# A change to a kernel

A Trainium2 kernel in raw Bass. Each change is traced through the code before it is run; then its result is given, and at the end why.

## The inputs

From the reference program:

~~~python
D_MODEL = 1024
BATCH = 1
SEQ = 512
DEPTH = 2
CTX_LEN = 256
GRID_W = 64
D_MIX = D_MODEL
W_ATTN = D_MIX // 4
W_FOURIER = D_MIX // 4
W_CONV = D_MIX // 4
W_POOL = D_MIX // 4
HEAD_DIM = 64
N_Q_HEADS = W_ATTN // HEAD_DIM
N_KV_HEADS = 2
Q_PER_KV = N_Q_HEADS // N_KV_HEADS
N_FOURIER_HEADS = 4
FOURIER_HEAD_DIM = W_FOURIER // N_FOURIER_HEADS
CONV_WIDTH = 31
POOL_WINDOWS = (2, 4, 8, 16)
POOL_GROUP = W_POOL // len(POOL_WINDOWS)
D_FF = -(-(8 * D_MODEL) // (3 * 256)) * 256
ROPE_THETA = 10000.0
Q_BLOCK = 128
EPS = 1e-6
ATTN_SCALE = HEAD_DIM ** -0.5
OFF_Q = 0
OFF_K = OFF_Q + N_Q_HEADS * HEAD_DIM
OFF_V = OFF_K + N_KV_HEADS * HEAD_DIM
OFF_F = OFF_V + N_KV_HEADS * HEAD_DIM
OFF_C = OFF_F + W_FOURIER
OFF_P = OFF_C + 2 * W_CONV
D_IN = OFF_P + W_POOL
RET_HEADS = 8
RET_DK = 64
RET_DV = 128
RET_CHUNK = 128
CONV_W = 1024
CONV_K = 3
MLA_HEADS = 8
MLA_NOPE = 128
MLA_ROPE = 64
MLA_DV = 128
Q_LORA = 384
KV_LORA = 256
ATTN_BLOCK = 128
ROPE_BASE = 10000.0
def setup_inputs(seed=0):
    out = dict(first_inputs(seed))
    for name, value in second_inputs(seed + 1).items():
        if name != "x":
            out[name + "_2"] = value
    return out
def setup_inputs(seed=0):
    import zlib
    import numpy as np
    out = dict(_drawn_inputs(seed))
    spreads = {}
    factors = {'g_norm1': 3.294,
     'q_norm_g': 8.0,
     'k_norm_g': 8.0,
     'conv_dw_b': 4.54,
     'conv_ln_g': 6.771,
     'conv_ln_b': 6.039,
     'pool_scale': 5.072,
     'post_norm_2': 3.716,
     'even_conv_b_2': 30.727,
     'ret_gn_2': 6.412,
     'q_a_norm_2': 8.0,
     'kv_a_norm_2': 4.925}
    for name, (base, spread) in spreads.items():
        noise = np.random.default_rng([zlib.crc32(name.encode()), seed]).standard_normal(out[name].shape)
        drawn = base * np.exp(spread * noise) if base else spread * noise
        out[name] = __import__('jax').numpy.asarray(drawn.astype(out[name].dtype))
    for name, factor in factors.items():
        out[name] = (out[name] * factor).astype(out[name].dtype)
    return out
~~~

## The kernel

This version passes the check below. Parts that the changes do not touch are left out, as marked.

~~~python
from contextlib import ExitStack
import numpy as np
import concourse.bass as bass
from concourse import mybir
F32 = mybir.dt.float32
F32R = mybir.dt.float32r
I32 = mybir.dt.int32
ALU = mybir.AluOpType
ACT = mybir.ActivationFunctionType
AX = mybir.AxisListType
P = 128
NX, NC = 512, 256
NT = NX + NC
DC = 8
FH = 11
EPS = 1e-6
RAW = 4
# ... lines 18 to 21 left out
SEGS = [(0, NX), (NX, NC)]
# ... lines 23 to 28 left out
        self.name, self.kc, self.n, self.j0, self.at = name, kc, n, j0, at
# ... lines 30 to 44 left out
GEMMS = plan()
GEMM = {g.name: g for g in GEMMS}
# ... lines 47 to 81 left out
def wait(eng, sem, value):
    if isinstance(value, int) and value <= 0:
        return
    eng.wait_ge(sem, value)
def build_program(nc, d):
    stack = ExitStack()
    with stack:
# ... lines 89 to 92 left out
        def sb(name, width, dt=F32):
# ... lines 94 to 97 left out
        X = Xf[:, :].rearrange("p (c t) -> p c t", c=DC)
# ... lines 99 to 114 left out
        def pa(name):
            a, w = PAR[name]
            return par[:, a:a + w]
# ... lines 118 to 140 left out
        W = [sb(f"work{s}", NT) for s in range(8)]
# ... lines 142 to 149 left out
        fsilu, fh = sb("ffn_silu", NT), sb("ffn_h", NT)
        endB = top[0]
        phase()
        QK = sb("ret_qk", 8 * NX)[:, :].rearrange("p (c t) -> p c t", c=8)
        VE = sb("ret_v", 4 * 1024)[:, :].rearrange("p (b f) -> p b f", b=4)
# ... lines 155 to 157 left out
        Y = at("layer_y", 8 * NX, F32, region + 16 * NX * 4)[:, :].rearrange("p (c t) -> p c t", c=8)
# ... lines 159 to 173 left out
        LAT = at("latent", 5 * NX, F32, region + 8 * NX * 4)[:, :].rearrange("p (c t) -> p c t", c=5)
        WL = [at(f"work_latent{s}", NX, F32, region + s * NX * 4) for s in range(8)]
        WY = [at(f"work_out{s}", NX, F32, region + (8 + s) * NX * 4) for s in range(8)]
        Y2 = at("layer_y2", 8 * NX, F32, region)[:, :].rearrange("p (c t) -> p c t", c=8)
# ... lines 178 to 181 left out
        G = [ps("prod0", 1024), ps("prod1", 1024)]
        M0, M1, MM = ps("misc0", 1024), ps("misc1", 512), ps("misc2", 512)
        SUMS = 1000
        def sem(name):
            return stack.enter_context(nc.semaphore(name))
        raw_landed = [sem(f"raw_landed{s}") for s in range(RAW)]
        hi_ready, lo_ready = sem("hi_ready"), sem("lo_ready")
        panel_done = sem("panel_done")
        bank_free = [sem("bank_free0"), sem("bank_free1")]
        mod_step, afac_ready, c_ready, c_landed = sem("mod_step"), sem("afac_ready"), sem("c_ready"), sem("c_landed")
        half_landed = [sem("half_landed0"), sem("half_landed1")]
# ... lines 193 to 198 stand in the diff
        conv_tick, dve_step, act_step = sem("conv_tick"), sem("dve_step"), sem("act_step")
        ft_ready, ft_copied, dft_landed, dft_used, fy_copied = (
            sem("ft_ready"), sem("ft_copied"), [sem("dft_landed0"), sem("dft_landed1")], sem("dft_used"), sem("fy_copied"))
        mp_ready, rb_ready, turned, turn_copied = sem("mp_ready"), sem("rb_ready"), sem("turned"), sem("turn_copied")
        qk_normed, rot_ready, rope_done = sem("qk_normed"), sem("rot_ready"), sem("rope_done")
        scores_ready, negmax_ready, exp_done = sem("scores_ready"), sem("negmax_ready"), sem("exp_done")
        probs_ready, probsT_ready, probsT_copied, pv_done = (
            sem("probs_ready"), sem("probsT_ready"), sem("probsT_copied"), sem("pv_done"))
        gated = sem("gated")
        ln_sum, ln_centered, ln_scaled, ln_act, pool_ready = (
            sem("ln_sum"), sem("ln_centered"), sem("ln_scaled"), sem("ln_act"), sem("pool_ready"))
        h_hi, h_lo = sem("h_hi"), sem("h_lo")
        decay_landed, ret_scores, ret_masked, ret_pv, ret_copied, ret_normed = (
            [sem("decay_landed0"), sem("decay_landed1")], sem("ret_scores"), sem("ret_masked"), sem("ret_pv"), sem("ret_copied"), sem("ret_normed"))
        ce_tick, trig = sem("ce_tick"), sem("trig")
# ... lines 214 to 227 left out
        def freed(eng, j):
            wait(eng, bank_free[j % 2], j // 2 + 1)
        def last(name):
            return GEMM[name].j0 + GEMM[name].n - 1
# ... lines 232 to 251 left out
        def _(sp):
# ... lines 253 to 261 left out
            def panels(name, first=0, stop=None):
                g = GEMM[name]
                def body(i, u):
# ... lines 265 to 272 left out
                    else:
                        wait(sp, lo_ready, j - RAW + 1)
# ... lines 275 to 278 left out
            sp.dma_start(X[:, :, :], d["xt"]).then_inc(x_landed, 16)
# ... lines 280 to 291 left out
            for c in range(DC):
                sp.wait_ge(resid_ready, DC + c + 1)
                sp.dma_start(d["out"][:, c, :], X[:, c, 0:NX]).then_inc(out_landed, 16)
            sp.wait_ge(out_landed, 16 * DC)
        @block.gpsimd
        def _(pool):
            for g in GEMMS:
# ... lines 299 to 301 left out
                    pool.wait_ge(hi_ready, j + 1)
                    nc.gpsimd.tensor_tensor(wlo[b][:, 0:w], raw[slot][:, 0:w], whi[b][:, 0:w].bitcast(F32),
                                            ALU.subtract).then_inc(lo_ready, 1)
# ... lines 305 to 311 stand in the diff
                def body(i, u):
                    j, b, used, _, _ = where(g, i, u)
                    p = 4 * i + u
                    pe.wait_ge(lo_ready, j + 1)
                    wait(pe, bank_free[b], used)
                    first = isinstance(p, int) and p == 0
                    tw = width(p) if callable(width) else width
                    segs = [s for s in SEGS if s[0] < tw]
                    for k in range(g.kc):
                        if first:
                            wait(pe, operand_lo, ready - g.kc + k + 1)
                        for q, (w, a) in enumerate(((whi, xh(k)), (whi, xl(k)), (wlo, xh(k)))):
                            for t0, tn in segs:
                                mm = pe.matmul(G[b][:, t0:t0 + tn], w[b][:, k * P:(k + 1) * P], a[:, t0:t0 + tn],
                                               start=(k == 0 and q == 0), stop=(k == g.kc - 1 and q == 2))
                    mm.then_inc(panel_done, 1)
# ... lines 328 to 343 stand in the diff
                    n["sq"] += 1
                pe.wait_ge(rs_ready, n["inst"] + 1)
                r = sq_tiles[2 + n["inst"] % 2]
                for tb in range(nb):
                    mm = pe.transpose(M0[:, tb * P:(tb + 1) * P], r[:, tb * P:(tb + 1) * P], ident)
                mm.then_inc(rb_ready, 1)
                n["inst"] += 1
            def turn(src, nb, free):
                free()
                half = 512 * (n["turn"] % 2) if nb == 4 else 0
                for tb in range(nb):
                    mm = pe.transpose(M0[:, half + tb * P:half + (tb + 1) * P], src[:, tb * P:(tb + 1) * P], ident)
                mm.then_inc(turned, 1)
                n["turn"] += 1
            def small_product(weights, source, segs, kc, m):
                wait(pe, operand_lo, n["op"])
                for k in range(kc):
                    for s, (t0, tn) in enumerate(segs):
                        mm = pe.matmul(M0[:, t0:t0 + tn], weights(k, m), source(k, s), start=(k == 0), stop=(k == kc - 1))
                mm.then_inc(mp_ready, 1)
                n["op"] += 1
            def rotate(chunk, perm):
                wait(pe, rope_done, n["rope"])
# ... lines 367 to 369 left out
            def attention(units, score, value, out, keys_tiles, ops_free):
                ends = head_ends(units)
                base = n["unit"]
                def scores(i):
# ... lines 374 to 376 left out
                    mm.then_inc(scores_ready, 1)
                def turn(i):
                    pe.wait_ge(probs_ready, base + i + 1)
                    wait(pe, probsT_copied, base + i)
                    for kb in range(units[i][3] // P):
                        mm = pe.transpose(M0[:, kb * P:(kb + 1) * P], keys_tiles[0][i % 2][:, kb * P:(kb + 1) * P], ident)
                    mm.then_inc(probsT_ready, 1)
                def weigh(i):
# ... lines 385 to 387 left out
                    if first:
                        done = sum(1 for e in ends if e < i)
                        wait(pe, operand_lo, n["op"] + done - ops_free + 1)
                    o = out(h, q0)
                    for kb in range(nk // P):
                        mm = pe.matmul(o, value(h, k0 // P + kb), keys_tiles[1][i % 2][:, kb * P:(kb + 1) * P],
                                       start=(kb == 0), stop=(kb == nk // P - 1))
                    mm.then_inc(pv_done, 1)
                scores(0)
                for i in range(len(units)):
                    if i + 1 < len(units):
                        scores(i + 1)
                    turn(i)
# ... lines 401 to 403 left out
                n["unit"] += len(units)
                n["op"] += len(ends)
# ... lines 406 to 412 stand in the diff
                freed(pe, g.j0 + 7)
                pe.wait_ge(small_landed, 16 * (l + 1))
                freed(pe, g.j0 + 12)
                turn(W[5], NT // P, lambda: None)
                pe.wait_ge(turn_copied, n["turn"])
                nb = width // P
                fb = 6 * l
                for tb in range(nb):
                    wait(pe, ft_copied, fb + tb - 1)
                    for c in range(2):
                        mm = pe.matmul(M0[:, 512 * (tb % 2) + 256 * c:512 * (tb % 2) + 256 * c + 256],
                                       PR[:, c, tb * P:(tb + 1) * P], dftd, start=True, stop=True)
                    mm.then_inc(ft_ready, 1)
                freed(pe, g.j0 + g.n - 1)
                freed(pe, g.j0 + g.n - 2)
                for tb in range(nb):
                    pe.wait_ge(ft_copied, fb + tb + 1)
                    pe.wait_ge(dft_landed[tb % 2], 16 * ((fb + tb) // 2 + 1))
                    t0, tn = SEGS[tb // 4]
                    lastb = tb == 3 or tb == 5
                    for c in range(2):
                        for q in range(2):
                            mm = pe.matmul(G[c][:, t0:t0 + tn], ftok[:, tb * 512 + c * 256 + q * P:tb * 512 + c * 256 + (q + 1) * P],
                                           dft[tb % 2][:, q * tn:(q + 1) * tn], start=(tb in (0, 4) and q == 0),
                                           stop=(lastb and q == 1))
                    mm.then_inc(dft_used, 1)
# ... lines 439 to 442 left out
                wait(pe, operand_lo, n["op"])
# ... lines 444 to 448 left out
                pe.wait_ge(rope_done, n["rope"])
# ... lines 450 to 460 left out
                wait(pe, operand_lo, n["op"])
                pe.wait_ge(conv_tick, CONV * (2 * len(segs)) + (CONV * 4 if l else 0))
                for c in range(2):
                    for t0, tn in segs:
                        mm = pe.matmul(M0[:, t0:t0 + tn], ones, acc[:, c, t0:t0 + tn], start=(c == 0), stop=(c == 1))
                mm.then_inc(ln_sum, 1)
                rms(2, width, W)
                pe.wait_ge(ln_act, 2 * (l + 1))
                for m in range(2):
                    small_product(lambda k, m: wpw[:, k, m * P:(m + 1) * P], lambda k, s: acc[:, k, segs[s][0]:segs[s][0] + segs[s][1]],
                                  segs, 2, m)
                pe.wait_ge(pool_ready, 2 * (l + 1))
# ... lines 473 to 485 stand in the diff
                freed(pe, j)
                turn((vfD if name == "ov" else vfE)[j % 2], NX // P, lambda: wait(pe, turn_copied, n["turn"] - 1))
            def ev_after(p):
                if p >= 1:
                    turn_value("ev", GEMM["ev"].j0 + p - 1)
                rotate(QK[:, p, :], co("perm2"))
            big("ev", xh, xl, NX, ready=n["op"], after=ev_after)
            turn_value("ev", last("ev"))
            pe.wait_ge(turn_copied, n["turn"])
            pe.wait_ge(rope_done, n["rope"])
            def ret_score(h):
                part = slice(64 * (h % 2), 64 * (h % 2) + 64)
                wait(pe, ret_masked, h - 1)
                for jb, c0, cn in RET_AT:
                    o = G[h % 2][:, c0:c0 + cn] if c0 < 1024 else M0[:, 512 * (h % 2):512 * (h % 2) + cn]
                    mm = pe.matmul(o, QK[part, 4 + h // 2, jb * P:(jb + 1) * P], QK[part, h // 2, jb * P:NX],
                                   start=True, stop=True)
                mm.then_inc(ret_scores, 1)
            ret_score(0)
            for h in range(8):
# ... lines 506 to 508 left out
                wait(pe, ret_copied, h - 1)
                o = (M1, MM)[h % 2]
                for q, (jb, c0, cn) in enumerate(RET_AT):
                    mm = pe.matmul(o[:, jb * P:NX], VE[:, jb, h * P:(h + 1) * P], scT[h % 2][:, c0:c0 + cn],
                                   start=(q == 0), stop=(q == 3))
                mm.then_inc(ret_pv, 1)
            for h in range(8):
                rms(1, NX, W, free=lambda: wait(pe, ret_normed, h))
            big("eg", xh, xl, NX, ready=n["op"])
            n["op"] += 8
            big("eout0", lambda k: MH[:, k, :], lambda k: ML[:, k, :], NX, ready=n["op"])
# ... lines 520 to 527 stand in the diff
            rms(3, NX, WL)
            rms(2, NX, WL, free=lambda: pe.wait_ge(t_ready, 8 * DC + 3))
            n["op"] += 5
            rotate(kr[:, 0:NX], co("perm2"))
            big("oq", xh, xl, NX, ready=n["op"] - 2)
            for c in range(4):
                freed(pe, GEMM["oq"].j0 + 8 + c)
                rotate(QR[:, 2 * c:2 * c + 2, :], co("perm2"))
            big("ok", lambda k: XH[:, 3 + k, :], lambda k: XL[:, 3 + k, :], NX, ready=n["op"])
            big("ov", lambda k: XH[:, 3 + k, :], lambda k: XL[:, 3 + k, :], NX, ready=n["op"],
                after=lambda p: turn_value("ov", GEMM["ov"].j0 + p - 1) if p else None)
            turn_value("ov", last("ov"))
            pe.wait_ge(turn_copied, n["turn"])
            pe.wait_ge(rope_done, n["rope"])
            def score2(unit, o):
                h, q0, _, nk = unit
                part = slice(64 * (h % 2), 64 * (h % 2) + 64)
                yield pe.matmul(o[:, 0:nk], QN[:, h, q0:q0 + P], KN[:, h, 0:nk], start=True, stop=False)
                piece = QR[part, 2 * (h // 2) + q0 // 256, q0 % 256:q0 % 256 + P]
                yield pe.matmul(o[:, 0:nk], piece, kr[part, 0:nk], start=False, stop=True)
# ... lines 548 to 557 stand in the diff
                    return
                w = KC_OF[j_static] * P
                act.wait_ge(raw_landed[j_static % RAW], 16 * (rnd + 1))
                nc.scalar.activation(whi[j_static % 2][:, 0:w], raw[j_static % RAW][:, 0:w], ACT.Copy).then_inc(hi_ready, 1)
            def stage(name, evac=None, after=None):
                g = GEMM[name]
                def body(i, u):
                    j, b, _, _, _ = where(g, i, u)
                    act.wait_ge(panel_done, j + 1)
                    if evac is not None:
                        evac(i, u, G[b], bank_free[b])
                    js = g.j0 + u + (4 * i if isinstance(i, int) else 4)
                    high(js + 2, (g.j0 + u + 2) // RAW + i + ring_shift(js + 2))
                    if after is not None:
                        after(i, u)
                each_panel(act, g, body)
            def rms(sources, width, Wt, ready):
                for c, src in enumerate(sources):
                    ready(c)
# ... lines 577 to 582 stand in the diff
                k, a = heads * width // P, 12 * (n["inst"] % 2)
                nc.scalar.activation(rootT[:, a:a + k], M0[:, SUMS:SUMS + k], ACT.Sqrt, bias=eps,
                                     scale=1.0 / dim).then_inc(sd_ready, 1)
                n["inst"] += 1
            def high_operand(dst, src, scale=None):
                if scale is None:
                    nc.scalar.activation(dst, src, ACT.Copy).then_inc(operand_hi, 1)
# ... lines 590 to 597 stand in the diff
                    n["t"] += 1
                    for s, (t0, tn) in enumerate([s for s in SEGS if s[0] < width]):
                        m = 2 * ((24 if which else 0) + c) + s
                        ins = nc.scalar.activation(XH[:, c, t0:t0 + tn], W[4 + c % 4][:, t0:t0 + tn], ACT.Identity,
# ... lines 602 to 609 stand in the diff
                    n["t"] += 1
                    high_operand(XH[:, dst + c, 0:NX], Wt[6 + c % 2][:, 0:NX])
            def mix_out(dst, width, scale=None):
                act.wait_ge(mp_ready, n["mp"] + 1)
                n["mp"] += 1
                high_operand(dst[:, 0:width], M0[:, 0:width], scale)
            def attention(units, scale, tiles, finish):
                ends = head_ends(units)
                base = n["unit"]
                def exps(i):
                    nk = units[i][3]
                    act.wait_ge(negmax_ready, base + i + 1)
                    wait(act, probsT_ready, base + i - 1 if i >= 2 else base)
# ... lines 623 to 625 left out
                def copies(i):
                    nk = units[i][3]
                    act.wait_ge(probsT_ready, base + i + 1)
                    wait(act, pv_done, base + i - 1 if i >= 2 else base)
                    nc.scalar.activation(tiles[1][i % 2][:, 0:nk], M0[:, 0:nk], ACT.Copy).then_inc(probsT_copied, 1)
# ... lines 631 to 642 left out
                n["unit"] += len(units)
# ... lines 644 to 646 left out
            high(0, ring_shift(0))
            high(1, ring_shift(0))
            act.wait_ge(x_landed, 16)
# ... lines 650 to 660 stand in the diff
                def win_out(i, u, src, free, l=l, segs=segs):
                    p = 4 * i + u
                    tw = win_width(l, p)
                    if p in (0, 2):
                        if p == 2:
                            freed(act, GEMM[f"win{l}"].j0 + 1)
# ... lines 667 to 676 left out
                    ins.then_inc(free, 1)
                stage(f"win{l}", win_out)
                n["turn"] += 1
                act.wait_ge(turned, n["turn"])
                nc.scalar.activation(vtok[:, 0:NT], M0[:, 0:NT], ACT.Copy).then_inc(turn_copied, 1)
                nb, fb = width // P, 6 * l
                for tb in range(2):
                    act.dma_start(dft[tb][:, 0:1024], d["dftx"][tb]).then_inc(dft_landed[tb % 2], 16)
                for tb in range(nb):
                    act.wait_ge(ft_ready, fb + tb + 1)
                    nc.scalar.activation(ftok[:, tb * 512:(tb + 1) * 512], M0[:, 512 * (tb % 2):512 * (tb % 2) + 512],
                                         ACT.Copy).then_inc(ft_copied, 1)
                for tb in range(2, nb):
                    act.wait_ge(dft_used, fb + tb - 1)
                    if tb < 4:
                        act.dma_start(dft[tb % 2][:, 0:1024], d["dftx"][tb]).then_inc(dft_landed[tb % 2], 16)
                    else:
                        act.dma_start(dft[tb % 2][:, 0:512], d["dftc"][tb - 4]).then_inc(dft_landed[tb % 2], 16)
# ... lines 695 to 710 left out
                for c in range(2):
                    act.wait_ge(ln_scaled, 2 * l + c + 1)
                    nc.scalar.activation(acc[:, c, 0:width], acc[:, c, 0:width], ACT.Silu, scale=pa(f"lng{l}")[:, c:c + 1],
                                         bias=pa(f"lnb{l}")[:, c:c + 1]).then_inc(ln_act, 1)
                for m in range(2):
# ... lines 716 to 723 stand in the diff
                        if u % 2 == 0:
                            wait(act, bank_free[(g.j0 + u - 1) % 2], (g.j0 + u - 1) // 2 + 2 * i + 1)
                            nc.scalar.activation(fsilu[:, 0:width], src[:, 0:width], ACT.Silu).then_inc(free, 1)
                    def hidden(i, u, g=g):
                        if u % 2:
                            _, b, used, _, _ = where(g, i, u)
                            act.wait_ge(bank_free[b], used + 1)
                            nc.scalar.activation(HH[:, 2 * i + u // 2, 0:width], fh[:, 0:width], ACT.Copy).then_inc(h_hi, 1)
                    def mod_load(i, u, base, count):
                        if isinstance(i, int) and 4 * i + u >= count:
                            return
                        wait(act, mod_step, 4 * (MOD_ALL + base + 4 * i + u))
                        for q in range(2):
                            act.dma_start(mod_half[q][:, :], d["wmod"][MOD_ALL + base + 4 * i + u, :, q * NX:(q + 1) * NX]
                                          ).then_inc(half_landed[q], 16)
                    def hidden_and_mod(i, u, hidden=hidden, half=half):
                        if l == 0:
# ... lines 741 to 752 stand in the diff
            stage("eqk", lambda i, u, src, free: nc.scalar.activation(QK[:, 4 * i + u, :], src[:, 0:NX], ACT.Copy).then_inc(free, 1))
            for h in range(2):
                act.dma_start(decay[h][:, :], d["decay"][h]).then_inc(decay_landed[h], 16)
            def value_stage(name, tiles, dst):
                def out(i, u, src, free):
                    nc.scalar.activation(tiles[(GEMM[name].j0 + u) % 2][:, 0:NX], src[:, 0:NX], ACT.Copy).then_inc(free, 1)
                def by_token(p):
                    act.wait_ge(turned, n["turn"] + 1)
# ... lines 761 to 773 left out
            for h in range(8):
                rms([RT[:, h, :]], NX, W, lambda _: act.wait_ge(ret_copied, 8))
                root(NX, 128)
            def eg_out(i, u, src, free):
                wait(act, t_ready, n["t"] - 1)
                nc.scalar.activation(W[4 + u % 2][:, 0:NX], src[:, 0:NX], ACT.Silu).then_inc(free, 1)
# ... lines 780 to 786 left out
            def ce_out(i, u, src, free):
                if u == 3:
                    wait(act, t_ready, t0 + i)
                    nc.scalar.activation(ce_s[:, 0:NX], src[:, 0:NX], ACT.Silu).then_inc(free, 1)
            def ce_high(i, u):
                if u == 3:
                    act.wait_ge(t_ready, t0 + i + 1)
                    nc.scalar.activation(MH[:, i, :], ce_z[:, 0:NX], ACT.Copy).then_inc(operand_hi, 1)
# ... lines 795 to 811 stand in the diff
                    nc.scalar.activation(QN[:, p, :], src[:, 0:NX], ACT.Copy).then_inc(free, 1)
                else:
                    nc.scalar.activation(QR[:, 2 * (p - 8):2 * (p - 8) + 2, :],
                                         src[:, 0:NX].rearrange("p (a t) -> p a t", a=2), ACT.Copy).then_inc(free, 1)
            act.wait_ge(operand_lo, n["op"])
            stage("oq", oq_out)
            stage("ok", lambda i, u, src, free: nc.scalar.activation(KN[:, 4 * i + u, :], src[:, 0:NX], ACT.Copy).then_inc(free, 1))
            act.wait_ge(rope_done, 8 + 8 + 5)
            value_stage("ov", vfD, VO)
            gates = [0]
            def finish2(h, q0, qn):
                gates[0] += 1
# ... lines 824 to 839 stand in the diff
                r = rootT[:, a:a + k]
                wait(dve, rb_ready, n["inst"] - 1)
                link(nc.vector.reciprocal(r, r))
                nc.vector.tensor_copy(Wt[2 + n["inst"] % 2][:, 0:width].rearrange("p (k f) -> p k f", k=k),
                                      r.unsqueeze(2).broadcast_to([P, k, P // heads])).then_inc(rs_ready, 1)
                n["inst"] += 1
                dve.wait_ge(rb_ready, n["inst"])
# ... lines 847 to 855 left out
            def norm_mod(l, which, width):
                r = invert(width, W)
                ws = [s for s in SEGS if s[0] < width]
                def low(c):
                    dve.wait_ge(operand_hi, n["op"] + 1)
                    for s, (t0, tn) in enumerate(ws):
                        m = 2 * ((24 if which else 0) + c) + s
                        ins = nc.vector.scalar_tensor_tensor(XL[:, c, t0:t0 + tn], W[4 + c % 4][:, t0:t0 + tn],
                                                             pa(f"mod{l}")[:, m:m + 1],
                                                             XH[:, c, t0:t0 + tn].bitcast(F32), ALU.add, ALU.subtract)
                    ins.then_inc(operand_lo, 1)
                    n["op"] += 1
                for c in range(DC):
                    if c >= 4:
                        dve.wait_ge(operand_lo, n["op"] - 1)
                    for s, (t0, tn) in enumerate(ws):
                        a = 16 * which + 8 * s + c
                        ins = nc.vector.scalar_tensor_tensor(W[4 + c % 4][:, t0:t0 + tn], X[:, c, t0:t0 + tn], afac[:, a:a + 1],
                                                             r[:, t0:t0 + tn], ALU.mult, ALU.mult)
                    ins.then_inc(t_ready, 1)
                    n["t"] += 1
                    if c:
                        low(c - 1)
                low(DC - 1)
            def norm_plain(sources, gain, Wt, dst):
                r = invert(NX, Wt)
                k = len(sources)
                for c in range(k + 1):
                    if c < k:
                        wait(dve, operand_lo, n["op"] - (1 if c < 2 else 0))
                        nc.vector.scalar_tensor_tensor(Wt[6 + c % 2][:, 0:NX], sources[c], gain[:, c:c + 1], r,
                                                       ALU.mult, ALU.mult).then_inc(t_ready, 1)
# ... lines 888 to 899 stand in the diff
                n["rope"] += 1
                link(nc.vector.tensor_tensor(view(tmp), view(M1[:, 0:NX]), view(sinT[:, :]), ALU.mult))
                link(nc.vector.tensor_tensor(chunk, chunk, view(cosT[:, :]), ALU.mult))
                nc.vector.tensor_tensor(chunk, chunk, view(tmp), ALU.add).then_inc(rope_done, 1)
            def mod_product(k, u, halves, landed):
                for q in range(2):
                    dve.wait_ge(*landed(q))
                    wait(dve, mod_step, 4 * k + 2 * q)
# ... lines 908 to 921 left out
            def ring_mod(k):
                r = mod_ring(k)
                src = raw[r % RAW]
                mod_product(k, k, (src[:, 0:NX], src[:, NX:2 * NX]), lambda q: (raw_landed[r % RAW], 16 * (r // RAW + 1)))
            def half_mod(i, u, base, count):
                if isinstance(i, int) and 4 * i + u >= count:
                    return
                mod_product(4 * i + (MOD_ALL + base + u), u, [m[:, :] for m in mod_half],
                            lambda q: (half_landed[q], 64 * i + 16 * (base + u + 1)))
                if isinstance(i, int) and 4 * i + u == count - 1:
                    last_sums(MOD_ALL + base + count - 1)
            def modulation(l, which):
                m3 = pa(f"mod{l}").rearrange("p (m s) -> p m s", s=2)
                for s in range(2):
                    ins = nc.vector.scalar_tensor_tensor(afac[:, 16 * which + 8 * s:16 * which + 8 * s + 8],
# ... lines 937 to 946 stand in the diff
                        ins = nc.vector.scalar_tensor_tensor(X[:, p, t0:t0 + tn], G[b][:, t0:t0 + tn],
                                                             pa(f"mod{l}")[:, col:col + 1],
                                                             X[:, p, t0:t0 + tn], ALU.mult, ALU.add)
# ... lines 950 to 955 stand in the diff
                def tops(i):
                    nk = units[i][3]
# ... lines 958 to 989 left out
            for l in range(2):
                width, segs = tok(l)
# ... lines 992 to 1073 left out
                for m in range(2):
                    low_operand(XL[:, 4 + m, 0:width], M0[:, 0:width], XH[:, 4 + m, 0:width])
                for m in range(2):
                    low_operand(XL[:, 6 + m, 0:width], M0[:, 0:width], XH[:, 6 + m, 0:width], pa(f"psc{l}")[:, m:m + 1])
# ... lines 1078 to 1084 stand in the diff
                for half in range(2):
                    g = GEMM[f"fin{l}{half}"]
                    def hidden(i, u, g=g, l=l, half=half):
                        if l == 0 and u % 2 == 0:
                            half_mod(i, u, 30 * half, 22)
# ... lines 1090 to 1094 left out
                        dve.wait_ge(bank_free[1 - b], (g.j0 + u - 1) // 2 + 2 * i + 1)
                        wait(dve, h_lo, e)
                        nc.vector.tensor_tensor(fh[:, 0:width], fsilu[:, 0:width], G[b][:, 0:width], ALU.mult).then_inc(bank_free[b], 1)
                        dve.wait_ge(h_hi, e + 1)
                        c = 2 * i + u // 2
                        nc.vector.tensor_tensor(HL[:, c, 0:width], fh[:, 0:width], HH[:, c, 0:width].bitcast(F32),
                                                ALU.subtract).then_inc(h_lo, 1)
                        if l == 0:
# ... lines 1103 to 1109 stand in the diff
                    modulation(1, 0)
                    modulation(1, 1)
            norm_plain([X[:, c, 0:NX] for c in range(DC)], pa("pre")[:, 0:8], W, 0)
# ... lines 1113 to 1133 left out
            for h in range(8):
                dve.wait_ge(ret_scores, h + 1)
                dve.wait_ge(decay_landed[h % 2], 16 * (h // 2 + 1))
                wait(dve, ret_pv, h - 1)
                for jb, c0, cn in RET_AT:
                    src = G[h % 2][:, c0:c0 + cn] if c0 < 1024 else M0[:, 512 * (h % 2):512 * (h % 2) + cn]
# ... lines 1140 to 1161 left out
            def short_conv(i, u):
# ... lines 1163 to 1168 left out
                elif u == 1:
                    dve.wait_ge(bank_free[1 - b], (g.j0 + u - 1) // 2 + 2 * i + 1)
# ... lines 1171 to 1182 left out
                else:
                    dve.wait_ge(bank_free[1 - b], (g.j0 + u - 1) // 2 + 2 * i + 1)
# ... lines 1185 to 1192 left out
            g = GEMM["eout1"]
            freed(dve, last("eout0"))
            freed(dve, last("eout0") - 1)
            for p in range(8):
# ... lines 1197 to 1205 stand in the diff
            norm_plain([LAT[:, c, :] for c in range(3, 5)], pa("kva"), WL, 3)
            rope(kr[:, 0:NX], dprobs[0][:, 0:NX])
            for c in range(4):
                freed(dve, GEMM["oq"].j0 + 8 + c)
                rope(QR[:, 2 * c:2 * c + 2, :], dprobs[0][:, 0:NX], True)
            def finish2(unit, h, q0, qn):
                o = (M1, MM)[h % 2]
                dve.wait_ge(pv_done, unit)
                nc.vector.tensor_tensor(SG[:, h, :], o[:, 0:NX], SG[:, h, :], ALU.mult).then_inc(gated, 1)
                low_operand(XL[:, h, 0:NX], SG[:, h, :], XH[:, h, 0:NX])
            attention(units2, 192.0 ** -0.5, (dprobs, dprobsT), finish2, True)
            g = GEMM["oout"]
            for p in range(8):
# ... lines 1219 to 1224 stand in the diff
def chunked(v):
    return np.ascontiguousarray(np.asarray(v).reshape(-1, P).T)
def panel(w, cols):
# ... lines 1228 to 1243 left out
        for half in range(2):
# ... lines 1245 to 1372 left out
~~~

## The check

Each version is built for the chip and then run in the instruction-level simulator with its race detector on. The run must end, and the outputs must be finite and agree with the reference within bounds. A version can fail by a data race, a semaphore race, a deadlock, NaN or inf, wrong values, a read of memory that it has not written, or a refusal by the build. The simulator fills memory that was never written with NaN and refuses most reads of bytes that still belong to an earlier tile.

## Change 1, to the kernel above

~~~diff
--- before.py
+++ after.py
@@ -193,6 +193,7 @@
         par_landed, x_landed, small_landed = sem("par_landed"), sem("x_landed"), sem("small_landed")
         rope_landed, out_landed = sem("rope_landed"), sem("out_landed")
         sq_ready, sq_used, sd_ready, rs_ready = sem("sq_ready"), sem("sq_used"), sem("sd_ready"), sem("rs_ready")
+        square_ready, square_added = sem("square_ready"), sem("square_added")
         t_ready = sem("t_ready")
         operand_hi, operand_lo = sem("operand_hi"), sem("operand_lo")
         resid_ready = sem("resid_ready")
@@ -305,7 +306,7 @@
                 each_panel(pool, g, body)
         @block.tensor
         def _(pe):
-            n = dict(sq=0, inst=0, op=0, rope=0, unit=0, turn=0)
+            n = dict(sq=0, inst=0, op=0, rope=0, unit=0, turn=0, added=0, direct=0)
             xh, xl = (lambda k: XH[:, k, :]), (lambda k: XL[:, k, :])
             def big(name, xh, xl, width, ready=0, after=None):
                 g = GEMM[name]
@@ -328,16 +329,22 @@
                     if after is not None:
                         after(p)
                 each_panel(pe, g, body)
-            def rms(nchunks, width, sq_tiles, by_head=False, free=None):
+            def rms(nchunks, width, sq_tiles, by_head=False, free=None, total=None):
                 h, nb = (2, width // P) if by_head else (1, width // P)
                 sel = co("half") if by_head else ones[:, 0:1]
                 wait(pe, sd_ready, n["inst"])
                 if free is not None:
                     free()
+                if total is not None:
+                    n["added"] += DC - 1
+                    pe.wait_ge(square_added, n["added"])
                 for c in range(nchunks):
-                    pe.wait_ge(sq_ready, n["sq"] + 1)
+                    if total is None:
+                        n["direct"] += 1
+                        pe.wait_ge(sq_ready, n["direct"])
+                    square = sq_tiles[n["sq"] % 2] if total is None else total
                     for tb in range(nb):
-                        mm = pe.matmul(M0[:, SUMS + h * tb:SUMS + h * tb + h], sq_tiles[n["sq"] % 2][:, tb * P:(tb + 1) * P], sel,
+                        mm = pe.matmul(M0[:, SUMS + h * tb:SUMS + h * tb + h], square[:, tb * P:(tb + 1) * P], sel,
                                        start=(c == 0 and tb == 0), stop=(c == nchunks - 1 and tb == nb - 1),
                                        skip_group_check=True)
                     mm.then_inc(sq_used, 1)
@@ -406,7 +413,10 @@
             pe.wait_ge(par_landed, 32)
             for l in range(2):
                 width, segs = tok(l)
-                rms(DC, NT, W)
+                if l == 0:
+                    rms(DC, NT, W)
+                else:
+                    rms(1, NT, W, total=fh)
                 n["op"] += DC
                 big(f"win{l}", xh, xl, lambda p, l=l: win_width(l, p), ready=n["op"])
                 g = GEMM[f"win{l}"]
@@ -473,13 +483,13 @@
                 for m in range(2):
                     small_product(lambda k, m: wpl[:, m, :], lambda k, s: pp[:, m, PP_AT[s]:PP_AT[s] + segs[s][1]], segs, 1, m)
                 big(f"wout{l}", xh, xl, width, ready=n["op"])
-                rms(DC, width, W)
+                rms(1, width, W, total=W[1])
                 n["op"] += DC
                 for half in range(2):
                     big(f"fin{l}{half}", xh, xl, width, ready=n["op"])
                     pe.wait_ge(h_lo, FH * (2 * l + half + 1))
                     big(f"fout{l}{half}", lambda k: HH[:, k, :], lambda k: HL[:, k, :], width, ready=n["op"])
-            rms(DC, NX, W)
+            rms(1, NX, W, total=fh)
             n["op"] += DC
             big("eqk", xh, xl, NX, ready=n["op"])
             def turn_value(name, j):
@@ -520,8 +530,8 @@
             big("econv", xh, xl, NX, ready=n["op"])
             n["op"] += 8
             big("eout1", lambda k: MH[:, k, :], lambda k: ML[:, k, :], NX, ready=n["op"])
-            rms(DC, NX, W)
-            rms(DC, NX, W, free=lambda: pe.wait_ge(resid_ready, 1))
+            rms(1, NX, W, total=W[1])
+            rms(1, NX, W, free=lambda: pe.wait_ge(resid_ready, DC), total=W[1])
             n["op"] += DC
             big("oin", xh, xl, NX, ready=n["op"])
             freed(pe, GEMM["oin"].j0 + 5)
@@ -548,10 +558,10 @@
             attention(units2, score2, lambda h, kb: VO[:, kb, h * P:(h + 1) * P],
                       lambda h, q0: (M1, MM)[h % 2][:, q0:q0 + P], (dprobs, dprobsT), 2)
             big("oout", xh, xl, NX, ready=n["op"])
-            rms(DC, NX, WY)
+            rms(1, NX, WY, total=WY[1])
         @block.scalar
         def _(act):
-            n = dict(sq=0, inst=0, op=0, mp=0, t=0, unit=0, turn=0)
+            n = dict(sq=0, squared=0, added=0, inst=0, op=0, mp=0, t=0, unit=0, turn=0)
             eps = co("eps")
             def high(j_static, rnd):
                 if j_static >= NPANEL:
@@ -577,6 +587,13 @@
                     wait(act, sq_used, n["sq"] - 1)
                     nc.scalar.activation(Wt[n["sq"] % 2][:, 0:width], src, ACT.Square).then_inc(sq_ready, 1)
                     n["sq"] += 1
+            def square(c, src, width, tile, total, ready):
+                ready(c)
+                if c > 1:
+                    act.wait_ge(square_added, n["added"])
+                nc.scalar.activation((total if c == 0 else tile)[:, 0:width], src, ACT.Square).then_inc(square_ready, 1)
+                n["added"] += c > 0
+                n["sq"] += c == DC - 1
             def root(width, dim, heads=1):
                 act.wait_ge(sq_used, n["sq"])
                 wait(act, rs_ready, n["inst"] - 1)
@@ -590,8 +607,7 @@
                 else:
                     nc.scalar.activation(dst, src, ACT.Copy, scale=scale).then_inc(operand_hi, 1)
                 n["op"] += 1
-            def norm_mod(l, which, width, ready):
-                rms([X[:, c, 0:width] for c in range(DC)], width, W, ready)
+            def norm_mod(l, which, width):
                 root(width, 1024)
                 for c in range(DC):
                     act.wait_ge(t_ready, n["t"] + 1)
@@ -602,8 +618,7 @@
                                                    bias=pa(f"mod{l}")[:, m:m + 1])
                     ins.then_inc(operand_hi, 1)
                     n["op"] += 1
-            def norm_plain(sources, dim, Wt, ready, dst):
-                rms(sources, NX, Wt, ready)
+            def norm_plain(sources, dim, Wt, dst):
                 root(NX, dim)
                 for c in range(len(sources)):
                     act.wait_ge(t_ready, n["t"] + 1)
@@ -650,11 +665,9 @@
             for l in range(2):
                 width, segs = tok(l)
                 nseg = len(segs)
-                def whole(c, l=l):
-                    if l == 1 and c == 0:
-                        freed(act, last("fout01"))
-                        freed(act, last("fout01") - 1)
-                norm_mod(l, 0, NT, whole)
+                if l == 0:
+                    rms([X[:, c, 0:NT] for c in range(DC)], NT, W, lambda c: None)
+                norm_mod(l, 0, NT)
                 act.dma_start(cosT[:, :], d["cosx"]).then_inc(rope_landed, 16)
                 act.dma_start(sinT[:, :], d["sinx"]).then_inc(rope_landed, 16)
                 act.dma_start(smallw[:, :], d["small"][l]).then_inc(small_landed, 16)
@@ -716,8 +729,10 @@
                     mix_out(XH[:, 4 + m, :], width)
                 for m in range(2):
                     mix_out(XH[:, 6 + m, :], width, pa(f"psc{l}")[:, m:m + 1])
-                stage(f"wout{l}")
-                norm_mod(l, 1, width, lambda c, l=l: freed(act, GEMM[f"wout{l}"].j0 + c))
+                def chunk_square(c, g, width, tile, total):
+                    square(c, X[:, c, 0:width], width, tile, total, lambda c: freed(act, g.j0 + c))
+                stage(f"wout{l}", None, lambda i, u, l=l: chunk_square(4 * i + u, GEMM[f"wout{l}"], width, W[0], W[1]))
+                norm_mod(l, 1, width)
                 for half in range(2):
                     g = GEMM[f"fin{l}{half}"]
                     def silu(i, u, src, free, g=g):
@@ -741,12 +756,15 @@
                             mod_load(i, u, 30 * half, 22)
                         hidden(i, u)
                     stage(g.name, silu, hidden_and_mod)
-                    stage(f"fout{l}{half}", None, (lambda i, u, half=half: mod_load(i, u, 22 + 30 * half, 4 if half else 8))
-                          if l == 0 else None)
+                    def mod_and_square(i, u, half=half):
+                        if l == 0:
+                            mod_load(i, u, 22 + 30 * half, 4 if half else 8)
+                        if half:
+                            chunk_square(4 * i + u, GEMM[f"fout{l}1"], width, fsilu, fh)
+                    stage(f"fout{l}{half}", None, mod_and_square)
             act.wait_ge(rope_done, 8)
             act.dma_start(sinT[:, :].bitcast(I32), d["pos"]).then_inc(rope_landed, 16)
-            norm_plain([X[:, c, 0:NX] for c in range(DC)], 1024, W,
-                       lambda c: (freed(act, last("fout11")), freed(act, last("fout11") - 1)) if c == 0 else None, 0)
+            norm_plain([X[:, c, 0:NX] for c in range(DC)], 1024, W, 0)
             act.wait_ge(trig, 2)
             nc.scalar.activation(sinT[:, :], W[0][:, 0:NX], ACT.Sin).then_inc(act_step, 1)
             nc.scalar.activation(cosT[:, :], W[1][:, 0:NX], ACT.Sin).then_inc(act_step, 1)
@@ -795,17 +813,21 @@
             stage("econv", ce_out, ce_high)
             n["t"] += 8
             n["op"] += 8
-            stage("eout1")
-            rms([Y[:, c, :] for c in range(DC)], NX, W, lambda c: freed(act, last("eout1") - 7 + c))
+            stage("eout1", None, lambda i, u: square(4 * i + u, Y[:, 4 * i + u, :], NX, W[0], W[1],
+                                                     lambda c: freed(act, GEMM["eout1"].j0 + c)))
             root(NX, 1024)
-            norm_plain([X[:, c, 0:NX] for c in range(DC)], 1024, W, lambda c: act.wait_ge(resid_ready, c + 1), 0)
+            for c in range(DC):
+                square(c, X[:, c, 0:NX], NX, W[0], W[1], lambda c: act.wait_ge(resid_ready, c + 1))
+            norm_plain([X[:, c, 0:NX] for c in range(DC)], 1024, W, 0)
             def oin_out(i, u, src, free):
                 p = 4 * i + u
                 dst = LAT[:, p, :] if p < 5 else kr[:, 0:NX] if p == 5 else SG[:, p - 6, :]
                 nc.scalar.activation(dst, src[:, 0:NX], ACT.Silu if p > 5 else ACT.Copy).then_inc(free, 1)
             stage("oin", oin_out)
-            norm_plain([LAT[:, c, :] for c in range(3)], 384, WL, lambda c: freed(act, GEMM["oin"].j0 + c), 0)
-            norm_plain([LAT[:, c, :] for c in range(3, 5)], 256, WL, lambda c: freed(act, GEMM["oin"].j0 + 3 + c), 3)
+            rms([LAT[:, c, :] for c in range(3)], NX, WL, lambda c: None)
+            norm_plain([LAT[:, c, :] for c in range(3)], 384, WL, 0)
+            rms([LAT[:, c, :] for c in range(3, 5)], NX, WL, lambda c: None)
+            norm_plain([LAT[:, c, :] for c in range(3, 5)], 256, WL, 3)
             def oq_out(i, u, src, free):
                 p = 4 * i + u
                 if p < 8:
@@ -824,16 +846,23 @@
                 act.wait_ge(gated, gates[0])
                 high_operand(XH[:, h, 0:NX], SG[:, h, :])
             attention(units2, 192.0 ** -0.5, (dprobs, dprobsT), finish2)
-            stage("oout")
-            rms([Y2[:, c, :] for c in range(DC)], NX, WY, lambda c: freed(act, last("oout") - 7 + c))
+            stage("oout", None, lambda i, u: square(4 * i + u, Y2[:, 4 * i + u, :], NX, WY[0], WY[1],
+                                                    lambda c: freed(act, GEMM["oout"].j0 + c)))
             root(NX, 1024)
         @block.vector
         def _(dve):
-            n = dict(inst=0, op=0, t=0, step=0, rope=0, unit=0)
+            n = dict(inst=0, op=0, t=0, step=0, rope=0, unit=0, squared=0, added=0)
             def link(ins):
                 n["step"] += 1
                 ins.then_inc(dve_step, 1)
                 dve.wait_ge(dve_step, n["step"])
+            def add_square(c, width, tile, total):
+                n["squared"] += 1
+                if c:
+                    dve.wait_ge(square_ready, n["squared"])
+                    wait(dve, square_added, n["added"])
+                    nc.vector.tensor_tensor(total[:, 0:width], total[:, 0:width], tile[:, 0:width], ALU.add).then_inc(square_added, 1)
+                    n["added"] += 1
             def invert(width, Wt, heads=1):
                 dve.wait_ge(sd_ready, n["inst"] + 1)
                 k, a = heads * width // P, 12 * (n["inst"] % 2)
@@ -888,12 +917,16 @@
                         n["t"] += 1
                     if c:
                         low_operand(XL[:, dst + c - 1, 0:NX], Wt[6 + (c - 1) % 2][:, 0:NX], XH[:, dst + c - 1, 0:NX])
-            def norm_post(Yt, gain, Wt):
+            def norm_post(Yt, gain, Wt, squares=False):
                 r = invert(NX, Wt)
                 for c in range(DC):
                     t = Wt[4 + c % 2][:, 0:NX]
                     link(nc.vector.scalar_tensor_tensor(t, Yt[:, c, :], gain[:, c:c + 1], r, ALU.mult, ALU.mult))
                     nc.vector.tensor_tensor(X[:, c, 0:NX], X[:, c, 0:NX], t, ALU.add).then_inc(resid_ready, 1)
+                    if squares and c:
+                        add_square(c - 1, NX, Wt[0], Wt[1])
+                if squares:
+                    add_square(DC - 1, NX, Wt[0], Wt[1])
             def rope(chunk, tmp, three=False):
                 view = (lambda a: a.rearrange("p (a t) -> p a t", a=2)) if three else (lambda a: a)
                 dve.wait_ge(rot_ready, n["rope"] + 1)
@@ -937,10 +970,12 @@
                                                          m3[:, 8 + 24 * which:16 + 24 * which, s], 1.0,
                                                          pa(("g1", "g2")[which] + str(l)), ALU.add, ALU.mult)
                 link(ins)
-            def gated_add(name, l, segs, m0, after=None):
+            def gated_add(name, l, segs, m0, after=None, squares=None):
                 g = GEMM[name]
                 for p in range(g.n):
                     j, b, _, _, _ = where(g, 0, p)
+                    if p and squares is not None:
+                        add_square(p - 1, *squares)
                     dve.wait_ge(panel_done, j + 1)
                     for s, (t0, tn) in enumerate(segs):
                         col = 2 * (m0 + p) + s
@@ -950,6 +985,8 @@
                     ins.then_inc(bank_free[b], 1)
                     if after is not None:
                         after(p)
+                if squares is not None:
+                    add_square(7, *squares)
             def attention(units, scale, tiles, finish, masked, beside=None):
                 ends = head_ends(units)
                 base = n["unit"]
@@ -1078,7 +1115,7 @@
                 if l == 0:
                     last_sums(MOD_ALL - 1)
                     modulation(0, 1)
-                gated_add(f"wout{l}", l, segs, 16)
+                gated_add(f"wout{l}", l, segs, 16, None, (width, W[0], W[1]))
                 freed(dve, last(f"wout{l}"))
                 freed(dve, last(f"wout{l}") - 1)
                 norm_mod(l, 1, width)
@@ -1103,7 +1140,8 @@
                             half_mod(i, u, 30 * half, 22)
                     each_panel(dve, g, hidden)
                     gated_add(f"fout{l}{half}", l, segs, 40,
-                              (lambda p, half=half: half_mod(0, p, 22 + 30 * half, 4 if half else 8)) if l == 0 else None)
+                              (lambda p, half=half: half_mod(0, p, 22 + 30 * half, 4 if half else 8)) if l == 0 else None,
+                              (width, fsilu, fh) if half else None)
                 freed(dve, last(f"fout{l}1"))
                 freed(dve, last(f"fout{l}1") - 1)
                 if l == 0:
@@ -1197,9 +1235,10 @@
                 j, b = g.j0 + p, (g.j0 + p) % 2
                 dve.wait_ge(panel_done, j + 1)
                 nc.vector.tensor_tensor(Y[:, p, :], G[b][:, 0:NX], Y[:, p, :], ALU.add).then_inc(bank_free[b], 1)
+                add_square(p, NX, W[0], W[1])
             freed(dve, last("eout1"))
             freed(dve, last("eout1") - 1)
-            norm_post(Y, pa("post")[:, 0:8], W)
+            norm_post(Y, pa("post")[:, 0:8], W, True)
             dve.wait_ge(resid_ready, 8)
             norm_plain([X[:, c, 0:NX] for c in range(DC)], pa("pre")[:, 8:16], W, 0)
             norm_plain([LAT[:, c, :] for c in range(3)], pa("qa"), WL, 0)
@@ -1219,6 +1258,7 @@
                 j, b = g.j0 + p, (g.j0 + p) % 2
                 dve.wait_ge(panel_done, j + 1)
                 nc.vector.tensor_copy(Y2[:, p, :], G[b][:, 0:NX]).then_inc(bank_free[b], 1)
+                add_square(p, NX, WY[0], WY[1])
             freed(dve, last("oout"))
             freed(dve, last("oout") - 1)
             norm_post(Y2, pa("post")[:, 8:16], WY)
~~~

### Trace

1. The diff, hunk by hunk.
- Semaphores `square_ready` and `square_added` are new.
- PE `rms` gains `total`. It waits `square_added` instead of `sq_ready`, which is now counted by `n["direct"]`, and multiplies one tile into `M0[:, SUMS...]`.
- PE call sites: layer 1's first norm and the `eqk` norm use `fh`. The `wout` and `eout1` norms and the following X norm use `W[1]`; `oout` uses `WY[1]`. The X norm's `free` becomes `resid_ready` 8.
- ACT gains `square`. `norm_mod` and `norm_plain` lose their inner `rms`. Squares move into the `after` of `wout`, `fout{l}1`, `eout1` and `oout`.
- ACT `oin`: both LAT `rms` calls now have a `ready` that does nothing.
- DVE gains `add_square`, called in `gated_add`, `norm_post`, the `eout1` loop and the `oout` loop.

2. Counts of `square_ready`/`square_added` in `wout0`. ACT c=0 writes `W[1]` (square_ready 1) and c=1 writes `W[0]` (2). DVE `add_square(0)` only sets squared=1. `add_square(1)` waits square_ready 2, skips the zero wait, adds, and square_added becomes 1. ACT c=2 has `n["added"]`=1, so it waits square_added 1 before overwriting `W[0]`. DVE c=2 waits square_ready 3 and square_added 1, which also covers its own read-after-write on `W[1]`. At c=7 ACT waits 6 and DVE makes it 7. PE added `DC - 1` = 7 and waits for 7. The next instance starts at 7 on all three engines; its c=2 waits 8, reached by that instance's first add. Each semaphore has a single incrementing engine and an exact count.

3. Counts of `sq_used`/`sq_ready`. ACT adds 1 to `n["sq"]` only at `c == DC - 1`; PE increments `sq_used` once for one chunk. `root` waits `sq_used` for `n["sq"]`, so they agree. Direct `rms` uses `n["sq"] % 2` for the tile on both engines, and `n["direct"]` counts exactly the ACT increments of `sq_ready`. The unused `n["squared"]` on ACT is harmless.

4. Is `c` a Python integer in `square`? `c == 0` and `c > 1` need that, yet `each_panel` is left out and some loops have a register `i`. The `ev` GEMM, 8 heads of 128 columns, also has 8 panels, and PE's callback uses `if p >= 1` and `QK[:, p, :]`, while `turn_value` indexes `[j % 2]`. Those need integers, so 8-panel stages unroll.

5. Can ACT and DVE block each other in `wout`? ACT body p does `panel_done`, then `high(js + 2, ...)`, then square(p), which waits `freed(j0+p)`. DVE at p first runs `add_square(p-1)`, then waits `panel_done`, then raises `bank_free`. Square 0 needs DVE p=0, which needs only panel 0. At p=3, DVE needs square 2; square 2 needs bank 2 freed (DVE p=2) and add 1 (DVE before p=2). Both precede. PE's panel 5 needs the weights that ACT prepared in body 3, ahead of square 3. At the end, `add_square(7, *squares)` needs square 7, which needs `freed(j0+7)`, already raised. No cycle.

6. Does `mod_load` in `fout01` close a cycle? ACT's load(p) waits `mod_step` for all products before p, meaning DVE's `half_mod(p-1)`. That runs right after DVE panel p-1 and needs load(p-1). Square(p-1) is behind load(p-1) on ACT, and DVE needs it only before panel p. For p≥4 of half 1, both sides return at `count`. Everything points backwards, so it advances.

7. First writes over old contents, with `fh` and `fsilu` in `fout{l}1`. DVE's last reads are the `fh` subtraction and the `fsilu` product in `fin`; both precede `gated_add` p=0, whose `bank_free` increment square 0 awaits. ACT's HH copy is earlier on its own queue, and what orders it is DVE's wait on `h_hi`, which also precedes `gated_add` p=0. PE reads HH and HL in `fout`, not these. `width` for layer 0 is NT (six blocks per `fb = 6 * l`), so layer 1's `rms(1, NT, W, total=fh)` reads only written bytes. Layer 1 writes NX and the `eqk` norm reads NX.

8. Does something overwrite `fh` before PE reads it? It lies in a phase area that other tensors may reuse. Printed ACT work after `fout01` is `root`, which waits `sq_used`, and only then the cosT/sinT/smallw DMAs. After layer 1, `eqk` writes QK after ACT's `root`. DVE's lines at the start of layer 1 and the omitted SP lines could hold an early write; they are left out, so this stays an unseen residue rather than a finding.

9. `W[0]`/`W[1]` in `wout` and `eout1`. Square 0 waits DVE's first panel update, after DVE's earlier W use. PE's reads of square tiles were collected by an earlier `root` through `sq_used`. Running PE panels read XH/XL or MH/ML. For the X squares after `eout1`, ACT's `root` has waited `sq_used`, and PE had waited the seventh add, so both `W[1]` (PE) and `W[0]` (DVE) are released. `norm_post` itself uses W[2] to W[5], so the tiles stay separate.

10. `oout` starts WY writes while PE still multiplies. Its operands are XH/XL; attention's PE reads precede panel `j0` in PE order, and square 0 waits DVE's copy of that panel. Y2 covers eight slots from `region`, and WY starts at slot 8, so the two do not overlap.

11. The emptied `ready` for LAT: ACT writes LAT in `oin_out` and reads it in `rms`. Same-queue FIFO alone does not prove completion. However, `oin_out` handles SG from panel 6 on, so panels continue past LAT. PE panel 6 waits `bank_free` for panel 4, incremented by the ACT write of LAT[4]; panel 5 did the same for panel 3. ACT then waits `panel_done` for panel 6 and later before `rms`. Completion of LAT[0..4] is therefore observed through PE.

12. Removed waits `freed(act, last("fout01"))` and `last("fout11")`: squares 6 and 7 wait the same two panels on ACT. DVE keeps its own `freed` pair.

13. PSUM and operands. The one-chunk product has `start` at tb=0 and `stop` at the last tb. The Trainium skill's PSUM page says that a later write onto cleared bits overwrites, so the other columns are fresh. Earlier readers of `M0` have finished: PE waits the seventh add, behind DVE's earlier M0 reads and ACT's seventh square. For the second X norm, `resid_ready` 8 means that `norm_post` has finished reading its M0 factor before the new transposes. The DVE adds take two SBUF inputs on all 128 partitions, and the ACT Square writes fp32 to SBUF. All are legal.

14. Values: the sum over chunks, then over partitions, is the same fp32 sum in another order. X is squared after its final update: `if half:` selects the second `fout`, and Y and Y2 are squared after their panel is stored.

15. Forecast: no printed line gives a fault. The riskiest new access is the early LAT read without `freed`, closed by `panel_done` behind PE's `bank_free` wait. The remaining doubt is an unseen write over `fh` at the start of layer 1. The change is expected to pass.

Verdict before the run: it passes the check (chance of passing: 80 in 100).

### Result

The version passed the check.

## Why change 1 passed

A near version deadlocked:

~~~text
DeadlockException: Deadlock detected!
simulate(): machine quiescent with 39 timeline(s) still parked — deadlock:
  core 0 I-1050: parked on SemWait { wait: SyncWait { sync_type: semaphore, id: 104, ant_name: Some("hi_ready"), wait_mode: sem_ge_imm, wait_value: Some(97), wait_reg: None }, receive_overhead_ns: 35 }
  core 0 I-11553: parked on SemWait { wait: SyncWait { sync_type: semaphore, id: 121, ant_name: Some("sq_used"), wait_mode: sem_ge_imm, wait_value: Some(17), wait_reg: None }, receive_overhead_ns: 4 }
[cut]
~~~

From that version to this one:

~~~diff
--- before.py
+++ after.py
@@ -307,5 +307,5 @@
         @block.tensor
         def _(pe):
-            n = dict(sq=0, inst=0, op=0, rope=0, unit=0, turn=0, added=0)
+            n = dict(sq=0, inst=0, op=0, rope=0, unit=0, turn=0, added=0, direct=0)
             xh, xl = (lambda k: XH[:, k, :]), (lambda k: XL[:, k, :])
             def big(name, xh, xl, width, ready=0, after=None):
@@ -341,5 +341,6 @@
                 for c in range(nchunks):
                     if total is None:
-                        pe.wait_ge(sq_ready, n["sq"] + 1)
+                        n["direct"] += 1
+                        pe.wait_ge(sq_ready, n["direct"])
                     square = sq_tiles[n["sq"] % 2] if total is None else total
                     for tb in range(nb):
~~~

The break was PE's wait on `sq_ready`. ACT raises it only in the direct `rms`, while summed norms raise `square_ready`. PE still adds one to `n["sq"]` for a summed norm, and so does ACT, so that `n["sq"] % 2` picks the same tile on both engines. The passing code keeps a separate count: `n["direct"] += 1`, then `pe.wait_ge(sq_ready, n["direct"])`.

The near version waited for `n["sq"] + 1`. After the first summed norm, `wout0`, that target stood one too high; after layer 1's first norm, two too high. The next direct norm's first target is then three above the increments made, and ACT's `wait(act, sq_used, n["sq"] - 1)` lets it write only two squares ahead of PE. PE therefore stops, and ACT's wait for `sq_used` at 17 is likely the `root` or `rms` wait behind those unserved squares. The parked `hi_ready` wait at 97 fits Pool waiting for panels that a stopped ACT no longer prepares. The message does not print PE's own wait; the differing lines pin it. The exact norm at 17 depends on left-out calls.

The deciding rule comes from the code: a wait target may count only increments that are made on the semaphore it waits for. The summed path is ordered by `square_added`, seven increments per norm on both sides.

On a chip. No chip run of this version is shown, and a pass in the simulator leaves that open.

The trace in hindsight. The forecast was right. Step 3 decided it: `n["direct"]` counts exactly ACT's increments of `sq_ready`, while `sq_used` and `n["sq"]` agree once per summed norm. Step 2's seven increments recount, as do step 5's order and step 12's two waits. Step 4 inferred unrolling from index uses because `each_panel` is left out, and step 8 left a possible early write over `fh` open. The pass, with the race detector on, settles both for the simulator. Step 11's order for LAT rests on printed waits through PE.

To carry over. When a change moves some uses of a shared helper to another semaphore, recount each wait that reuses the helper's counter, and check that its target advances only on the calls that still raise that semaphore.
